# A change to a kernel

A Trainium2 kernel in raw Bass. Each change is traced through the code before it is run; then its result is given, and at the end why.

## The inputs

From the reference program:

~~~python
D_MODEL = 1024
BATCH = 1
SEQ = 512
DEPTH = 2
N_MIXERS = 2
N_POOL_GROUPS = 4
POOL_GROUP = D_MODEL // N_POOL_GROUPS
POOL_WINDOWS = (2, 4, 8, 16)
N_HEADS = 16
QK_NOPE = 64
QK_ROPE = 32
V_HEAD = 64
Q_LORA = D_MODEL // 4
KV_LORA = D_MODEL // 8
ROPE_THETA = 10000.0
D_FF = 11 * D_MODEL // 4
Q_BLOCK = 128
EPS = 1e-6
N_MOD = 9
N_POOL_LAYERS = (DEPTH + 1) // 2
N_MLA_LAYERS = DEPTH // 2
ATTN_SCALE = (QK_NOPE + QK_ROPE) ** -0.5
HEAD_DIM = 64
SB_HEADS = 8
SB_WIDTH = SB_HEADS * HEAD_DIM
NSA_HEADS = 8
NSA_KV_HEADS = 2
NSA_GROUP = NSA_HEADS // NSA_KV_HEADS
NSA_WIDTH = NSA_HEADS * HEAD_DIM
NSA_KV_WIDTH = NSA_KV_HEADS * HEAD_DIM
NSA_BRANCHES = 3
CMP_LEN = 32
CMP_STRIDE = 16
CMP_HIDDEN = 256
SEL_BLOCK = 64
SEL_TOP_N = 8
WINDOW = 512
NORM_EPS = 1e-6
FORCED_BONUS = 1e4
NEG_INF = -1e30
N_IN = 4 * SB_WIDTH + NSA_WIDTH + 6 * NSA_KV_WIDTH + NSA_BRANCHES * NSA_HEADS + NSA_WIDTH + 2 * D_MODEL
_drawn_inputs = setup_inputs
def setup_inputs(seed=0):
    out = dict(first_inputs(seed))
    for name, value in second_inputs(seed + 1).items():
        if name != "x":
            out[name + "_2"] = value
    return out
def setup_inputs(seed=0):
    import zlib
    import numpy as np
    out = dict(_drawn_inputs(seed))
    spreads = {}
    factors = {'pool_b': 3.956,
     'mla_q_norm': 6.183,
     'norm_g_2': 8.0,
     'q_norm_g_2': 8.0,
     'k_norm_g_2': 8.0,
     'cmp_pe_2': 8.0,
     'cmp_b1_2': 8.0}
    for name, (base, spread) in spreads.items():
        noise = np.random.default_rng([zlib.crc32(name.encode()), seed]).standard_normal(out[name].shape)
        drawn = base * np.exp(spread * noise) if base else spread * noise
        out[name] = __import__('jax').numpy.asarray(drawn.astype(out[name].dtype))
    for name, factor in factors.items():
        out[name] = (out[name] * factor).astype(out[name].dtype)
    return out
~~~

## The kernel

This version passes the check below. Parts that the changes do not touch are left out, as marked.

~~~python
from contextlib import ExitStack
import numpy as np
import concourse.bass as bass
from concourse import mybir
ALU = mybir.AluOpType
ACT = mybir.ActivationFunctionType
AXX = mybir.AxisListType.X
F32 = mybir.dt.float32
F32R = mybir.dt.float32r
I32 = mybir.dt.int32
P = 128
D = 1024
S = 512
# ... lines 14 to 17 left out
RAW, RING, LEAD = 2, 4, 2
PAIRS = (NF - 2) // 2
HALF = S // 2
HEADS = 16
EPS = 1e-6
ATTN_SCALE = 96 ** -0.5
# ... lines 24 to 30 left out
        self.sem, self.values, self.planned, self.given = sem, {}, 0, 0
# ... lines 32 to 39 left out
    def at(self, label):
        return self.values[label]
    def give(self, instruction, label):
        self.given += 1
        assert self.values[label] == self.given, (label, self.values[label], self.given)
        instruction.then_inc(self.sem, 1)
# ... lines 46 to 50 left out
        self.tile, self.sem, self.count, self.free = tile, sem, 0, None
# ... lines 52 to 56 left out
        self.engine, self.sem, self.n = engine, sem, 0
# ... lines 58 to 67 left out
        self.at, self.n = {}, 0
    def add(self, name, n):
        self.at[name] = self.n
# ... lines 71 to 80 left out
NCONSTR = 6
def kernel_program(nc, stream, ada, xT, params, consts, constsr, pool_band, mla_rope, rope_cst,
                   pos, w2, held, out, NU):
    col = param_columns()
    with ExitStack() as ctx:
        top = [(nc.sbuf_base + 63) // 64 * 64]
        def at(name, shape, dt=F32):
            size = 4 * int(np.prod(shape[1:]))
            made = nc.alloc_sbuf_tensor_at(name, shape, dt, offset=top[0])
            top[0] += (size + 31) // 32 * 32
            return made
# ... lines 92 to 178 left out
        psum = ctx.enter_context(nc.psum_tensor("psum", [P, 8, S], F32))
# ... lines 180 to 189 left out
        stage_loaded = sem("stage_loaded")
        hi_ready, lo_ready, lo_begun = sem("hi_ready"), sem("lo_ready"), sem("lo_begun")
# ... lines 192 to 196 left out
        prod = Signal(sem("products"))
        evac = Signal(sem("evacuated"))
# ... lines 199 to 211 left out
        part_hi = Signal(sem("part_hi"))
# ... lines 213 to 224 left out
        own = {}
        def bank(g):
            return psum[:, g % 4]
# ... lines 228 to 278 left out
        def plan_ffn(L):
# ... lines 280 to 296 left out
            for j in range(PAIRS):
# ... lines 298 to 311 left out
                plan_pair_load(L, j, "last", w, d + 3, u + 6, (lo_ready, u + 7))
# ... lines 313 to 330 left out
        def plan_pool(L):
            own[L, "u"], own[L, "g"] = cur.u, cur.g
            plan_pre(L)
            part_hi.plan((L, "band"))
# ... lines 335 to 351 left out
        def split_hi(act, u):
            if u >= own["units"]:
                return
            tile, ready, count = source[u]
            act.wait_ge(ready, count)
            if u >= RING:
                act.wait_ge(prod.sem, prod.at(("u", u - RING)))
            act.activation(w_hi[:, u % RING], tile, ACT.Copy,
                           scale=-1.0 if u in negated else 1.0).then_inc(hi_ready, 1)
        def split_lo(dve, u, early=False):
            if not early and (own["by_gpsimd"] <= u < own["ffn3", "u"] + LEAD or u >= own["by_gpsimd_2"] - LEAD):
                return
            if u == own["ffn3", "u"] + LEAD:
                dve.wait_ge(lo_ready, u)
            dve.wait_ge(hi_ready, u + 1)
            low = w_hi[:, u % RING].bitcast(F32)
            if u in negated:
                op = dve.scalar_tensor_tensor(out=w_lo[:, u % RING], in0=source[u][0], scalar=-1.0, in1=low,
                                              op0=ALU.mult, op1=ALU.subtract)
            else:
                op = dve.tensor_tensor(w_lo[:, u % RING], source[u][0], low, ALU.subtract)
            op.then_inc(lo_ready, 1)
        def low_gpsimd(pool, u):
            pool.wait_ge(hi_ready, u + 1)
            pool.tensor_tensor(w_lo[:, u % RING], source[u][0], w_hi[:, u % RING].bitcast(F32),
                               ALU.subtract).then_inc(lo_ready, 1)
        def lows_gpsimd(pool, first, end):
            pool.wait_ge(lo_ready, first)
# ... lines 380 to 394 left out
        def unit_blocks(u, blocks, width=P):
            s = u % RING
# ... lines 397 to 402 left out
        def dense_first(pe, L, u, g, units, lag=4):
            for k in range(NC + lag):
                if k < NC:
                    pe.wait_ge(h_ready.sem, h_ready.at((L, k)))
                for m in range(units):
# ... lines 408 to 410 left out
                    if c == 0:
                        pe.wait_ge(lo_ready, u + m + 1)
# ... lines 413 to 417 left out
        def dense(pe, u, g):
            pe.wait_ge(lo_ready, u + 1)
# ... lines 420 to 467 left out
        def pre_act(act, L, shift=None, between=None):
            for c in range(NC):
                act.wait_ge(scaled.sem, scaled.at((L, c)))
                if shift is None:
                    op = act.activation(h_hi[:, c], tb[:, c % 2], ACT.Copy)
                else:
                    op = act.activation(h_hi[:, c], tb[:, c % 2], ACT.Identity, bias=mod[:, shift, c:c + 1])
                part_hi.give(op, (L, c))
# ... lines 476 to 487 left out
        def low_dve(dve, L, c, shift):
            dve.wait_ge(part_hi.sem, part_hi.at((L, c)))
# ... lines 490 to 501 left out
        def pre_dve(dve, L, columns, shift=None):
# ... lines 503 to 508 left out
        def post_chunk_act(act, L, n, g, y, scale=1.0 / 32, bias=0.0):
# ... lines 510 to 588 left out
        def post_act(act, L, ahead):
# ... lines 590 to 592 left out
            if ahead is not None:
                split_hi(act, ahead)
            act.wait_ge(means.sem, means.at(F))
            roots.give(act.activation(stat[:, 3], stat[:, 0], ACT.Sqrt, bias=eps[:, 0:1]), (F, "s"))
            if ahead is not None:
                split_hi(act, ahead + 1)
        def post_dve(dve, own_order, L, y, after, columns, shift, ahead):
# ... lines 600 to 618 left out
            for c in range(NC):
# ... lines 620 to 631 left out
                if ahead is not None and c in (1, 3):
                    split_lo(dve, ahead + c // 2, early=True)
# ... lines 634 to 708 left out
        POST = {"ffn0": (gains(0, 0), 2, 0.5, "pool"), "pool": (gains(0, 1), 5, 1.0, "ffn1"),
                "ffn1": (gains(0, 2), 8, 0.5, "ffn2"), "ffn2": (gains(1, 0), 11, 0.5, "mla"),
                "mla": (gains(1, 1), 14, 1.0, "ffn3"), "ffn3": (gains(1, 2), 17, 0.5, ("hy", 0))}
        PRE = {"pool": (gains(0, 1), 3), "ffn1": (gains(0, 2), 6), "ffn2": (gains(1, 0), 9),
               "mla": (gains(1, 1), 12), "ffn3": (gains(1, 2), 15)}
# ... lines 714 to 759 left out
        def halves_of(tile, odd, second):
            return [tile[:, 2 * k + odd, HALF * second:HALF * second + HALF] for k in range(4)]
        def moving_h(odd, second):
            return list(zip(halves_of(h_hi, odd, second), halves_of(h_lo, odd, second)))
# ... lines 764 to 769 left out
        def pair_pe(pe, L, j):
            u = own[L, j]
            of_a, of_b, of_c = pair_banks(j)
            def product(r, b, moving, first):
                pe.wait_ge(lo_ready, u + r + 1)
# ... lines 775 to 808 left out
        def ffn_pe(pe, L):
# ... lines 810 to 823 left out
            for k in range(24):
                n, m = divmod(k, 3)
                ks = range(8 * m, min(8 * m + 8, NF))
                pe.wait_ge(lo_ready, u1 + k + 1)
# ... lines 828 to 842 left out
        def keep_act(act, L, j, name, r, until):
# ... lines 844 to 847 left out
            snap.give(act.activation(kept(name), psum[:, b], ACT.Copy), (L, j, name))
# ... lines 849 to 852 left out
        def a_hi_act(act, L, i):
# ... lines 854 to 858 left out
            a_hi_ready.give(act.activation(a_two_hi(i), a_two(i), ACT.Copy, scale=-1.0 if i else 1.0), (L, i))
# ... lines 860 to 864 left out
        def pair_act(act, L, j):
            u, final = own[L, j], j == PAIRS - 1
            split_hi(act, u + 3)
            keep_act(act, L, j, "p1", 0, "g1")
            split_hi(act, u + 4)
# ... lines 870 to 872 left out
            split_hi(act, u + 5)
# ... lines 874 to 876 left out
            split_hi(act, u + 6)
# ... lines 878 to 880 left out
            split_hi(act, u + 7)
# ... lines 882 to 884 left out
            split_hi(act, u + 8)
# ... lines 886 to 888 left out
            split_hi(act, u + 9)
# ... lines 890 to 893 left out
        def combine_hi_act(act, L, x):
            act.wait_ge(combined.sem, combined.at((L, x)))
            combined_hi.give(act.activation(t_hi[:, x], t_sum[:, x], ACT.Copy), (L, x))
        def ffn_act(act, L, shift):
# ... lines 898 to 901 left out
            if L == "ffn0":
                split_hi(act, u0 + 2)
                split_hi(act, u0 + 3)
# ... lines 905 to 907 left out
            for q in range(2):
                split_hi(act, u0 + 4 + q)
# ... lines 910 to 912 left out
            split_hi(act, u0 + 6)
# ... lines 914 to 918 left out
            for k in range(24):
                if k:
                    split_hi(act, u1 + k + LEAD)
# ... lines 922 to 988 left out
        def combine_dve(dve, L):
            even, odd = (h_full[:, side:NC:2] for side in range(2))
            first, second = slice(0, HALF), slice(HALF, S)
            dve.wait_ge(full.sem, full.at((L, NC - 1)))
            combined.give(dve.tensor_tensor(t_sum[:, U], even[:, :, first], even[:, :, second], ALU.subtract), (L, U))
# ... lines 994 to 996 left out
            combined.give(dve.tensor_tensor(t_sum[:, T2], t_sum[:, U], odd[:, :, second], ALU.add), (L, T2))
            combine_lo_dve(dve, L, U)
            combined.give(dve.tensor_tensor(t_sum[:, T3], odd[:, :, second], even[:, :, second], ALU.subtract), (L, T3))
# ... lines 1000 to 1092 left out
        def pool_pe(pe, L):
            u, g = own[L, "u"], own[L, "g"]
            for group in range(4):
                pair, half = divmod(group, 2)
                s = (u + pair) % RING
                pe.wait_ge(lo_ready, u + pair + 1)
# ... lines 1099 to 1134 left out
        def pool_act(act, L, before):
            act.wait_ge(x_ready.sem, x_ready.at((before, 0)))
            act.dma_start(band[:], pool_band).then_inc(stage_loaded, 16)
            pre_act(act, L, 3)
            u, g = own[L, "u"], own[L, "g"]
            for n in range(8):
                if n == 4:
                    act.wait_ge(stage_loaded, 16)
                    part_hi.give(act.activation(band_hi[:], band[:], ACT.Copy), (L, "band"))
                    split_hi(act, u + 2)
                    split_hi(act, u + 3)
                pair, t = divmod(n, 4)
                evac_split_act(act, g + n, z_hi[:, t, 512 * pair:512 * pair + 512])
# ... lines 1148 to 1152 left out
        def pool_dve(dve, own_order, L):
# ... lines 1154 to 1165 left out
            dve.wait_ge(part_hi.sem, part_hi.at((L, "band")))
# ... lines 1167 to 1184 left out
        def softmax_pe(pe, L, A, extra):
# ... lines 1186 to 1193 left out
            def turn(k):
# ... lines 1195 to 1198 left out
                elif A["bank7"] != "mla" and k == 1:
                    pe.wait_ge(std_ready.sem, std_ready.at(A["bank7"]))
                w = A["width"](t, i)
                n = -(-w // P)
                for b in range(n):
                    mm = pe.transpose(psum[:, 6 + k % 2, b * P:b * P + P],
                                      A["p"][:, k % 2, b * P:b * P + P], A["ident"])
                turned.give(mm, (L, k))
            if A["bank7"] != "mla":
# ... lines 1208 to 1216 stand in the diff
                    values_pe(pe, L, A, k // 4 - 1, A["parts"].get(k % 4, ()))
                if L == "mla":
                    turn(k)
                extra(pe, "pe", k, 1)
            values_pe(pe, L, A, A["tasks"] - 1, range(len(A["passes"])))
            extra(pe, "pe", last)
        def values_pe(pe, L, A, t, passes):
# ... lines 1224 to 1238 left out
        def softmax_act(act, L, A, extra):
            last = 4 * A["tasks"]
            def hi(k):
# ... lines 1242 to 1247 left out
                turned_hi.give(act.activation(
                    A["place"](0, t, rows, n, i),
                    psum[0:rows, 6 + k % 2, 0:n * P].rearrange("p (a n) -> p a n", n=P), ACT.Copy), (L, k))
            if A["bank7"] != "mla":
                extra(act, "act", -1)
            for k in range(last):
# ... lines 1254 to 1261 left out
                extra(act, "act", k, 0)
                if k:
                    hi(k - 1)
                extra(act, "act", k, 1)
            hi(last - 1)
            extra(act, "act", last)
        def softmax_dve(dve, order, L, A, extra):
# ... lines 1269 to 1296 left out
            if A["bank7"] != "mla":
                extra(dve, "dve", -1)
            maximum(0)
            for k in range(last):
                maximum(k + 1)
                scale(k)
                extra(dve, "dve", k, 0)
                if k:
                    lo(k - 1)
                extra(dve, "dve", k, 1)
            lo(last - 1)
            extra(dve, "dve", last)
# ... lines 1309 to 1315 left out
        def evac_split_act(act, g, hi, factor=1.0):
            act.wait_ge(prod.sem, prod.at(("g", g)))
            evac_hi.give(act.activation(hi, bank(g), ACT.Copy, scale=factor), g)
# ... lines 1319 to 1349 left out
        def plan_mla(L):
# ... lines 1351 to 1364 left out
            part_hi.plan((L, "zeros"))
            for c in range(2):
                scaled.plan((L, "cq", c))
                part_hi.plan((L, "cq", c))
                h_ready.plan((L, "cq", c))
            scaled.plan((L, "kv"))
            part_hi.plan((L, "kv"))
# ... lines 1372 to 1374 left out
            part_hi.plan((L, "rot", "k"))
# ... lines 1376 to 1383 left out
            for c in range(4):
                for signal in (sums, scaled, part_hi, h_ready):
# ... lines 1386 to 1432 left out
        def mla_scores(pe, t, i, dst):
            q, ev = slice(i * P, (i + 1) * P), own["mla", "events"]
# ... lines 1435 to 1439 left out
        def mla_free(pe, g, t):
            free_bank(pe, g)
            pe.wait_ge(evac.sem, evac.at(("g", own["mla", "events"]["v", t // 2])))
        mla_attention = {
# ... lines 1444 to 1452 left out
            "group": lambda t: (own["mla", "events"]["pv", t // 2], t % 2 == 0, t % 2 == 1,
                                bank(own["mla", "events"]["pv", t // 2])),
            "free": mla_free,
            "bank7": "mla",
# ... lines 1457 to 1459 left out
        def mla_extra(L):
            def product(pe, kind, p):
                g, u = own[L, "events"][kind, p], own[L, "unit_of"](kind, p)
                free_bank(pe, g)
                pe.wait_ge(lo_ready, u + 1)
# ... lines 1465 to 1480 left out
            def high(act, kind, p):
# ... lines 1482 to 1484 left out
                if kind == "v":
# ... lines 1486 to 1488 left out
                    evac_hi.give(act.activation(vt_hi[:, p % 2, :, 0:3:2, :], values_view(g), ACT.Copy), g)
                elif kind == "pv":
                    evac_split_act(act, g, on_hi[:, p])
                else:
                    act.wait_ge(prod.sem, prod.at(("g", g)))
                    for side, (rows, slot, hi, _) in enumerate(heads(kind, p)):
                        op = act.activation(hi[rows, slot], bank(g)[rows], ACT.Copy,
                                            scale=ATTN_SCALE if kind == "q" else 1.0)
                    evac_hi.give(op, g)
            def low(dve, kind, p):
# ... lines 1499 to 1506 left out
                else:
                    for rows, slot, hi, lo in heads(kind, p):
                        op = dve.scalar_tensor_tensor(out=lo[rows, slot], in0=bank(g)[rows],
                                                      scalar=ATTN_SCALE if kind == "q" else 1.0,
# ... lines 1511 to 1513 left out
            def run(eng, who, k, phase=0):
# ... lines 1515 to 1520 left out
                else:
                    t, i = divmod(k, 4)
                    p, at_ = t // 2, (t % 2, i)
                    if who == "act" and phase == 1 and k == 4 * 12 + 1:
                        split_hi(eng, own[L, "wo"])
# ... lines 1526 to 1555 left out
        def rotary(r):
            return ta[:, r] if r < 2 else turned_q[:, r - 2]
        def mla_pe(pe, L):
# ... lines 1559 to 1567 left out
            pe.wait_ge(stage_loaded, own[L, "loaded"])
# ... lines 1569 to 1572 left out
            pe.wait_ge(lo_ready, u + 1)
# ... lines 1574 to 1579 left out
            for r in range(4):
# ... lines 1581 to 1583 left out
                sums.give(pe.matmul(psum[:, ROTARY_BANKS[r % 2]], mconst[:], rotary(r), start=True, stop=True),
# ... lines 1585 to 1591 left out
            for n in range(NC):
                pe.wait_ge(lo_ready, u + n + 1)
# ... lines 1594 to 1607 left out
        def split_value_act(act, label, src, hi, factor=1.0):
            act.wait_ge(scaled.sem, scaled.at(label))
            part_hi.give(act.activation(hi, src, ACT.Copy, scale=factor), label)
        def split_value_dve(dve, label, src, hi, lo):
            dve.wait_ge(part_hi.sem, part_hi.at(label))
            h_ready.give(dve.tensor_tensor(lo, src, hi.bitcast(F32), ALU.subtract), label)
        def mla_act(act, order, L):
            u, g = own[L, "u"], own[L, "g"]
            def zeros(c):
                tile = (qt_hi, qt_lo, kt_hi, kt_lo)[c // 2]
                rows, first = ((slice(96, 128), 0), (slice(0, 32), 1))[c % 2]
                act.activation(tile[rows, first:4:2], ones[rows, 0:1].unsqueeze(2).broadcast_to((32, 2, S)), ACT.Copy, scale=0.0)
            pre_act(act, L, 12, between=zeros)
            for tile in (vt_hi, vt_lo):
                op = act.activation(tile[:, :, :, 1, :].rearrange("p a b n -> p (a b) n"),
                                    ones[:, 0:1].unsqueeze(2).broadcast_to((P, 8, 64)), ACT.Copy, scale=0.0)
            part_hi.give(op, (L, "zeros"))
            act.dma_start(mrope[:], mla_rope).then_inc(stage_loaded, 16)
            act.dma_start(mconst[:], consts[:, PERM32 * P:(PERM32 + 1) * P]).then_inc(stage_loaded, 16)
# ... lines 1627 to 1630 left out
            split_hi(act, u + 4)
# ... lines 1632 to 1638 left out
            for rows, first in ((slice(64, 96), 0), (slice(32, 64), 1)):
                op = act.activation(kt_hi[rows, first:4:2], tb[rows, 1:2].broadcast_to((32, 2, S)), ACT.Copy)
            part_hi.give(op, (L, "rot", "k"))
            u, g = u + 4, g + 4
            for k in range(1, 5):
                split_hi(act, u + k)
# ... lines 1645 to 1650 left out
            split_hi(act, u + 1)
            out_act(act, L, u, g, y_mla_block)
        def out_act(act, L, u, g, y):
            preload(act, ACT.Sqrt)
            for n in range(NC):
                split_hi(act, u + n + LEAD)
# ... lines 1657 to 1663 left out
        def mla_dve(dve, order, L):
# ... lines 1665 to 1676 left out
                scaled.give(dve.scalar_tensor_tensor(out=ta[:, c], in0=lat[:, c], scalar=par[:, qn + c:qn + c + 1],
                                                     in1=psum[:, 6], op0=ALU.mult, op1=ALU.mult), (L, "cq", c))
            dve.wait_ge(spread.sem, spread.at((L, "nkv")))
            scaled.give(dve.scalar_tensor_tensor(out=tb[:, 0], in0=lat[:, 2], scalar=par[:, kn:kn + 1],
                                                 in1=psum[:, 5], op0=ALU.mult, op1=ALU.mult), (L, "kv"))
            for c in range(2):
                split_value_dve(dve, (L, "cq", c), ta[:, c], cq_hi[:, c], cq_lo[:, c])
# ... lines 1684 to 1698 stand in the diff
                order.link(dve.tensor_tensor(tb[:, r % 2], rotary(r), mrope[:, 0], ALU.mult))
            def by_sine(r):
                dve.wait_ge(sums.sem, sums.at((L, "rot", r)))
                order.step(dve.tensor_tensor((std, rstd)[r % 2][:], psum[:, ROTARY_BANKS[r % 2]], mrope[:, 1],
                                             ALU.mult))
                scaled.give(dve.tensor_tensor(tb[:, r % 2], tb[:, r % 2], (std, rstd)[r % 2][:], ALU.add),
                            (L, "rot", r))
            for first in (0, 2):
# ... lines 1707 to 1710 left out
                if first == 2:
                    dve.wait_ge(part_hi.sem, part_hi.at((L, "zeros")))
# ... lines 1713 to 1728 left out
        ya_hi = at("ya_hi", [P, 4, S], F32R)
        ya_lo = at("ya_lo", [P, 4, S], F32R)
        crr = at("crr", [P, NCONSTR, P], F32R)
# ... lines 1732 to 1757 left out
        cload = at("cload", [P, NCONSTR, P])
# ... lines 1759 to 1826 left out
        gated = Signal(sem("merge_gates"))
        filled = Signal(sem("merge_products"))
        MERGE = []
        for pair in range(4):
            MERGE += [("ga", 2 * pair, 3 * pair), ("ga", 2 * pair + 1, 3 * pair + 1),
                      ("a", 2 * pair, 3 * pair + 2), ("a", 2 * pair + 1, 3 * pair + 2)]
        MERGE += [("gb", n, 12 + n) for n in range(NC)]
        MERGE_LENGTH = {"ga": 3 * NC, "gb": 3 * NC, "a": 3 * NC // 2}
        MERGE_FIRST = [0]
        for kind, _, _ in MERGE:
            MERGE_FIRST.append(MERGE_FIRST[-1] + MERGE_LENGTH[kind])
        MERGE_UNITS, MERGE_STEP = 20, MERGE_FIRST[-1] // 96
        def merge_at(x):
            f = max(f for f in range(len(MERGE)) if MERGE_FIRST[f] <= x)
# ... lines 1841 to 1849 left out
        G_N, G_Z, G_H, G_T, G_W = 8, (12, 14, 17, 20), (13, 15), (16, 19), (18, 21)
        B_UNITS, B_GROUPS, ITEMS = 23, 22, 6
        def plan_hybrid(l):
# ... lines 1853 to 1856 left out
            own[L, "loaded0"] = 16 * (stage_loads[0] + 3) if l == 0 else 16 * stage_loads[0]
# ... lines 1858 to 1862 left out
            if l == 0:
                part_hi.plan("crr")
# ... lines 1865 to 1885 left out
            for h in range(8):
                if h % 2 == 0:
                    prod.plan(("sb", L, h))
                else:
# ... lines 1890 to 1892 left out
                    part_hi.plan((L, "ya", h // 2))
                    h_ready.plan((L, "ya", h // 2))
                    own[L, "sbg", h // 2] = group()
            own[L, "ub"], own[L, "gb"] = cur.u, cur.g
            ub, gb = cur.u, cur.g
            cur.u, cur.g = ub + B_UNITS, gb + B_GROUPS
            def unit(p, *groups):
                prod.plan(("u", ub + p))
                for n in groups:
                    prod.values["g", gb + n] = prod.planned
            def product(n):
                prod.plan(("g", gb + n))
# ... lines 1905 to 1921 left out
            product(G_W[0])
# ... lines 1923 to 1926 left out
            product(G_W[1])
# ... lines 1928 to 1936 left out
            for n in (0, 1, *range(2, 8), *range(G_N, G_N + 4), G_Z[0], G_Z[1], G_H[0], G_T[0], G_Z[2], G_W[0],
                      G_H[1], G_T[1], G_Z[3], G_W[1]):
                evac.plan(("g", gb + n))
            for t in range(4):
                evac_hi.plan(gb + G_N + t)
            evac_hi.plan(gb + G_W[1])
# ... lines 1943 to 1945 left out
            part_hi.plan((L, "pick"), (L, "f", 0), (L, "f", 1), (L, "inv"))
# ... lines 1947 to 1953 left out
            for n in range(7):
                part_hi.plan((L, "rot", n))
# ... lines 1956 to 1959 left out
            def plan_values(t):
                if t % 3 == 2:
# ... lines 1962 to 1965 left out
                    if t % 6 == 5:
                        scaled.plan((L, "yz", t // 6))
                        part_hi.plan((L, "yb", t // 6))
# ... lines 1969 to 1972 left out
            for k in range(96):
                for f in merge_ends(k):
                    kind, i, unit = MERGE[f]
                    prod.plan(("f", L, f))
                    prod.values["u", own[L, "uf"] + unit] = prod.planned
                    (filled if kind == "a" else gated).plan((L, f))
# ... lines 1979 to 1982 left out
            for n in range(NC):
# ... lines 1984 to 1989 left out
                part_hi.plan((L, "mg", n))
# ... lines 1991 to 2001 left out
        def natural_pe(pe, u, g, per_unit, width, units_of, between=None):
            for m in range(units_of):
                if m and between is not None:
                    between(m)
                pe.wait_ge(lo_ready, u + m + 1)
                s = (u + m) % RING
# ... lines 2008 to 2037 left out
        def sb_pe(pe, L):
            def z(m):
# ... lines 2040 to 2047 left out
                for j, q, b, at_ in sb_blocks(L, m):
                    keys = slice(j * P, (j + 1) * P)
                    three_passes(pe, psum[:, b, at_:at_ + S - j * P],
                                 [(k_hi[:, h % 2, keys], k_lo[:, h % 2, keys])],
                                 [(ya_hi[:, h // 2, q], ya_lo[:, h // 2, q])],
                                 first=(at_ == 0), last=False, skip=True)
                    mm = pe.matmul(psum[:, b, at_:at_ + P], crr[:, R_IDENT], crr[:, R_STRICT_T], start=False,
                                   stop=True, skip_group_check=True)
                zs.give(mm, (L, m))
            def accumulate(m):
                pe.wait_ge(softplus.sem, softplus.at((L, m)))
                for j, q, b, at_ in sb_blocks(L, m):
                    for jj in range(j, 4):
                        dst = psum[:, b, at_ + (jj - j) * P:at_ + S - j * P]
                        for part in (sp_hi, sp_lo):
                            mm = pe.matmul(dst, crr[:, R_NEGTRI if jj == j else R_NEGONES],
# ... lines 2064 to 2127 left out
        def sb_out_act(act, L, p):
            act.wait_ge(evac.sem, evac.at(("g", own[L, "sbg", p])))
            part_hi.give(act.activation(ya_hi[:, p], rstd[:], ACT.Copy), (L, "ya", p))
        def sb_dve(dve, order, L):
# ... lines 2132 to 2157 left out
            def out(p, phase):
# ... lines 2159 to 2165 left out
                else:
                    dve.wait_ge(part_hi.sem, part_hi.at((L, "ya", p)))
                    h_ready.give(dve.tensor_tensor(ya_lo[:, p], rstd[:], ya_hi[:, p].bitcast(F32),
# ... lines 2169 to 2180 left out
        def nsa_attention(l):
# ... lines 2182 to 2184 left out
            def run(pe, t, i, dst):
                c, side, b = parts(t)
                if t == 2 and i == 0:
                    pe.wait_ge(h_ready.sem, h_ready.at((L, "rot", 6)))
                    pe.wait_ge(evac.sem, evac.at(("g", own[L, "gb"] + G_W[1])))
# ... lines 2190 to 2196 left out
                if b < 2:
                    return pe.matmul(dst[:, i * P:(i + 1) * P], crr[:, R_IDENT], crr[:, R_CAUSAL],
                                     start=False, stop=True, skip_group_check=True)
                return pe.matmul(dst, crr[:, R_IDENT], crr[:, R_NEG31, 32 * i:32 * i + 32],
# ... lines 2201 to 2228 left out
        def free_merge_bank(pe, L, f):
            if f >= 2:
                done = filled if MERGE[f - 2][0] == "a" else gated
                pe.wait_ge(done.sem, done.at((L, f - 2)))
        def merge_pe(pe, L, k):
            for x in range(MERGE_STEP * k, MERGE_STEP * (k + 1)):
                f, n = merge_at(x)
                kind, i, unit = MERGE[f]
                u, per = own[L, "uf"] + unit, MERGE_LENGTH[kind] // 3
                if n == 0:
                    pe.wait_ge(lo_ready, u + 1)
# ... lines 2240 to 2242 left out
                moving = ((ya_hi, ya_lo) if kind == "a" else (h_hi, h_lo))[mi][:, c]
# ... lines 2244 to 2247 left out
        def merge_ends(k):
            return [f for f in range(len(MERGE)) if (MERGE_FIRST[f + 1] - 1) // MERGE_STEP == k]
        def merge_act(act, L, k):
            for f in merge_ends(k - 1):
                kind, i, unit = MERGE[f]
# ... lines 2253 to 2255 left out
                if kind == "ga":
                    if i >= 2:
                        act.wait_ge(filled.sem, filled.at((L, MERGE.index(("a", i - 2, unit - i % 2 - 1)))))
# ... lines 2259 to 2261 left out
                gated.give(act.activation(dst, merge_bank(f), ACT.Tanh, scale=0.5), (L, f))
            for f in range(len(MERGE)):
                if MERGE_FIRST[f] // MERGE_STEP == k and (f == 0 or MERGE[f - 1][2] != MERGE[f][2]):
                    split_hi(act, own[L, "uf"] + MERGE[f][2] + LEAD)
        def merge_low_dve(dve, u, part):
# ... lines 2267 to 2270 left out
            op = dve.tensor_tensor(w_lo[:, u % RING, columns], source[u][0][:, columns],
                                   w_hi[:, u % RING, columns].bitcast(F32), ALU.subtract)
# ... lines 2273 to 2275 left out
            else:
                op.then_inc(lo_ready, 1)
        def merge_dve(dve, L, k):
            for f in merge_ends(k - 1):
                kind, i, unit = MERGE[f]
                if kind == "a":
                    dve.wait_ge(prod.sem, prod.at(("f", L, f)))
                    dve.wait_ge(gated.sem, gated.at((L, MERGE.index(("ga", i, unit - 2 + i % 2)))))
                    filled.give(dve.scalar_tensor_tensor(out=merged_a(i), in0=sq[:, i % 2], scalar=1.0,
                                                         in1=merge_bank(f), op0=ALU.add, op1=ALU.mult), (L, f))
            for f in range(len(MERGE)):
                if f == 0 or MERGE[f - 1][2] != MERGE[f][2]:
                    part = k - 1 - MERGE_FIRST[f] // MERGE_STEP
                    if part in (0, 1):
                        if f == 0 and part == 0:
                            dve.wait_ge(lo_ready, own[L, "uf"] + LEAD)
                        merge_low_dve(dve, own[L, "uf"] + MERGE[f][2] + LEAD, part)
        def nsa_extra(L):
            def copy_low_act(act, x):
# ... lines 2295 to 2298 left out
                evac_hi.give(act.activation(low_part[HALVES[x % 2], 0], sparse_out(x)[HALVES[1 - x % 2]], ACT.Copy), g)
# ... lines 2300 to 2309 left out
            def gated_high_act(act, c):
                act.wait_ge(scaled.sem, scaled.at((L, "yz", c)))
                part_hi.give(act.activation(nq_hi[:, c], rstd[:], ACT.Copy), (L, "yb", c))
            def gated_low_dve(dve, c):
                dve.wait_ge(part_hi.sem, part_hi.at((L, "yb", c)))
# ... lines 2315 to 2358 left out
        def item_act(act, l, n):
            L, g = ("hy", l), own[("hy", l), "gb"] + B_Q + n
# ... lines 2361 to 2364 left out
            sq_ready.give(act.activation(item(n)[0], bank(g), ACT.Copy, scale=item_gain(l, n)), (L, "n", n))
# ... lines 2366 to 2372 left out
        def item_cosine_dve(dve, l, n):
            L, g = ("hy", l), own[("hy", l), "gb"] + B_Q + n
# ... lines 2375 to 2386 left out
        def inverses_act(act, L):
            act.wait_ge(rstd_ready.sem, rstd_ready.at((L, "n")))
            part_hi.give(act.activation(inv_hi[0:2 * ITEMS], rstd[0:2 * ITEMS], ACT.Copy), (L, "inv"))
        def inverses_dve(dve, L):
            dve.wait_ge(std_ready.sem, std_ready.at((L, "n")))
            rstd_ready.give(dve.reciprocal(rstd[0:2 * ITEMS], std[0:2 * ITEMS]), (L, "n"))
            dve.wait_ge(part_hi.sem, part_hi.at((L, "inv")))
# ... lines 2394 to 2410 left out
        def item_hi_act(act, L, n):
            act.wait_ge(scaled.sem, scaled.at((L, "rot", n)))
            for rows, side in SIDES:
                if n < 4:
                    op = act.activation((nq_first, nq_second)[side][rows, n], item_scaled(n)[rows], ACT.Copy)
                    continue
                for half in (rows, OTHER[side]):
                    op = act.activation(keys_hi[half, side, n - 4], item_scaled(n)[rows], ACT.Copy)
            part_hi.give(op, (L, "rot", n))
        def item_lo_dve(dve, order, L, n):
            dve.wait_ge(part_hi.sem, part_hi.at((L, "rot", n)))
# ... lines 2422 to 2439 left out
        def key_square_act(act, l):
            L = ("hy", l)
            act.wait_ge(evac.sem, evac.at(("g", own[L, "gb"] + G_W[0])))
            sq_ready.give(act.activation(sq[:, 0, 0:32], kcf[:], ACT.Square), (L, "n", 6))
        def key_root_act(act, L):
            act.wait_ge(sums.sem, sums.at((L, "n", 6)))
            std_ready.give(act.activation(std[:, 0:32], psum[:, 7, 0:32], ACT.Sqrt, scale=1.0 / 64,
                                          bias=eps[:, 0:1]), (L, "n", 6))
# ... lines 2448 to 2467 left out
        def key_hi_act(act, L):
            act.wait_ge(scaled.sem, scaled.at((L, "rot", 6)))
            for rows, side in SIDES:
                op = act.activation(kc_hi[rows, side], tb[rows, 1, KEY["turned"]], ACT.Copy)
            part_hi.give(op, (L, "rot", 6))
        def key_lo_dve(dve, order, L):
            dve.wait_ge(part_hi.sem, part_hi.at((L, "rot", 6)))
# ... lines 2475 to 2480 left out
        def hybrid_pe(pe, l):
# ... lines 2482 to 2493 left out
            if l == 0:
                pe.wait_ge(part_hi.sem, part_hi.at("crr"))
                pe.wait_ge(stage_loaded, own[L, "loaded0"])
            pe.wait_ge(evac.sem, evac.at(("g", g + 15)))
            sb_pe(pe, L)
            u, g = own[L, "ub"], own[L, "gb"]
# ... lines 2500 to 2505 left out
            def hidden(kv, m):
# ... lines 2507 to 2511 left out
                pe.wait_ge(lo_ready, v + 1)
                ws = [tuple(w[:, v % RING, 256 * a:256 * a + 256] for w in (w_hi, w_lo)) for a in range(4)]
# ... lines 2514 to 2525 left out
            def compressed(kv):
                to = g + G_W[kv]
                pe.wait_ge(value.sem, value.at((L, "hid", kv)))
                pe.wait_ge(stage_loaded, own[L, "loaded1"])
# ... lines 2530 to 2566 left out
            pe.wait_ge(h_ready.sem, h_ready.at((L, "rot", ITEMS - 1)))
            softmax_pe(pe, L, attention, nsa_extra(L))
            u, g = own[L, "uc"], own[L, "gc"]
            early = -g % 4
            pe.wait_ge(evac.sem, evac.at(("g", own[L, "ng", 6])))
            pe.wait_ge(lo_ready, u + early // 2 + 1)
            def merged(n, chunks, first, last):
                blocks_of = [4 * (n % 2) + c for c in chunks]
# ... lines 2575 to 2585 stand in the diff
                    mm = merged(n, range(4), True, True)
                prod.give(mm, ("u", u + n // 2) if n % 2 else ("g", g + n))
            u, g = own[L, "ud"], own[L, "gd"]
            pe.wait_ge(lo_ready, u + 1)
            free_bank(pe, g)
            for k in range(NC):
                pe.wait_ge(h_ready.sem, h_ready.at((L, "mg", k)))
                mm = three_passes(pe, bank(g), unit_blocks(u, [k]), [(mg_hi[:, k], mg_lo(k))],
# ... lines 2594 to 2596 left out
            for n in range(1, NC):
                pe.wait_ge(lo_ready, u + n + 1)
# ... lines 2599 to 2603 left out
        def hybrid_act(act, order, l, before):
# ... lines 2605 to 2607 left out
            if l == 1:
                full_act(act, L, [(X[:, c], stream_ready(before, c)) for c in range(NC)])
                split_hi(act, u + 2)
                split_hi(act, u + 3)
            pre_act(act, L)
            act.wait_ge(*stream_ready(before, NC - 1))
            act.dma_start(held, X[:]).then_inc(x_held, 16)
            if l == 0:
# ... lines 2616 to 2628 stand in the diff
                act.wait_ge(prod.sem, prod.at(("g", g + c)))
# ... lines 2630 to 2638 stand in the diff
                    ACT.Copy), g + 8 + t)
            for c in range(4):
                split_hi(act, u + 12 + c + RING)
                act.wait_ge(evac.sem, evac.at(("g", g + 12 + c)))
                value.give(act.activation(za[:, c], za[:, c], ACT.Silu), (L, "za", c))
            sb_act(act, order, L)
            u, g = own[L, "ub"], own[L, "gb"]
            act.wait_ge(prod.sem, prod.at(("sb", L, 7)))
            act.wait_ge(evac.sem, evac.at(("g", g - 1)))
            act.dma_start(posi[:], pos).then_inc(stage_loaded, 16)
            act.dma_start(w2s[:], w2[l]).then_inc(stage_loaded, 16)
            act.dma_start(rc[:], rope_cst).then_inc(stage_loaded, 16)
# ... lines 2651 to 2662 left out
            def high(p):
                split_hi(act, u + p)
            part_hi.give(act.activation(pick[0:2 * ITEMS].rearrange("p (a b) -> p a b", b=64),
                                        ident[0:2 * ITEMS, 0:2 * ITEMS].unsqueeze(2).broadcast_to((2 * ITEMS, 2 * ITEMS, 64)),
                                        ACT.Copy), (L, "pick"))
# ... lines 2668 to 2690 left out
            for t in range(4):
                act.wait_ge(prod.sem, prod.at(("g", g + G_N + t)))
                evac_hi.give(act.activation(
                    nv[:, t, :, 0:4:3, :],
                    bank(g + G_N + t)[:, 0:256].rearrange("p (a b n) -> p a b n", a=2, b=2), ACT.Copy), g + G_N + t)
# ... lines 2696 to 2706 left out
            high(17)
            item_hi_act(act, L, 5)
            high(18)
            gate_hidden(1)
            high(19)
            high(20)
            hidden_silu(0)
# ... lines 2714 to 2723 stand in the diff
            act.wait_ge(prod.sem, prod.at(("g", g + G_W[1])))
            act.wait_ge(scaled.sem, scaled.at((L, "vc")))
            evac_hi.give(act.activation(vc[0:NCMP, 0:4:3, :],
                                        bank(g + G_W[1])[0:NCMP, 0:P].rearrange("p (a n) -> p a n", a=2),
                                        ACT.Copy), g + G_W[1])
            softmax_act(act, L, attention, nsa_extra(L))
            act.dma_start(X[:], held).then_inc(x_back, 16)
            u = own[L, "uc"]
            for n in range(NC):
                if n % 2 == 0:
                    split_hi(act, u + n // 2 + LEAD)
# ... lines 2735 to 2737 left out
            for n in range(NC):
                split_hi(act, u + n + LEAD)
        def tables_dve(dve, order, L):
            a, t = flat(ta, TAB), flat(pn, TAB)
            dve.wait_ge(stage_loaded, own[L, "loaded1"])
# ... lines 2743 to 2766 left out
        def hybrid_dve(dve, order, l):
# ... lines 2768 to 2776 left out
            for c in range(8):
                split_lo(dve, u + c + LEAD)
                if c < 4:
                    rows, side = SIDES[c % 2]
                    if l == 0 and c == 2:
                        dve.wait_ge(part_hi.sem, part_hi.at("crr"))
                    order.link(dve.memset(ka[rows, :, 1 - c // 2, 1 - side].bitcast(F32), 0.0))
                    evac_split_dve(dve, g + c, ya_hi[:, c], ya_lo[:, c], 0.125)
# ... lines 2785 to 2805 left out
            u, g = own[L, "ub"], own[L, "gb"]
# ... lines 2807 to 2890 left out
            dve.wait_ge(prod.sem, prod.at(("g", g + G_W[0])))
            evac.give(dve.tensor_copy(kcf[:, 0:NCMP], bank(g + G_W[0])[:, 0:NCMP]), ("g", g + G_W[0]))
# ... lines 2893 to 2898 left out
            dve.wait_ge(evac_hi.sem, evac_hi.at(g + G_W[1]))
            evac.give(dve.tensor_tensor(
                vc[0:NCMP, 1:3, :], bank(g + G_W[1])[0:NCMP, 0:P].rearrange("p (a n) -> p a n", a=2),
                vc[0:NCMP, 0:4:3, :].bitcast(F32), ALU.subtract), ("g", g + G_W[1]))
# ... lines 2903 to 2905 left out
            def merge_lo(n):
                dve.wait_ge(part_hi.sem, part_hi.at((L, "mg", n)))
# ... lines 2908 to 2933 left out
        plan_mla("mla")
# ... lines 2935 to 2940 left out
        own["by_gpsimd"] = own["mla", "u"] + 2 * LEAD
# ... lines 2942 to 2944 left out
        def _(sp):
# ... lines 2946 to 2956 left out
            for u in range(own["mla", "u"], own["ffn3", "u"]):
                if u == own["mla", "wo"] + 2:
                    rope_sp(sp, "mla")
# ... lines 2960 to 2990 left out
        def _(pe):
# ... lines 2992 to 2996 left out
            mla_pe(pe, "mla")
# ... lines 2998 to 3001 left out
        def _(act):
# ... lines 3003 to 3009 left out
            split_hi(act, 0)
            split_hi(act, 1)
# ... lines 3012 to 3015 left out
            mla_act(act, order, "mla")
# ... lines 3017 to 3020 left out
        def _(dve):
# ... lines 3022 to 3030 left out
            dve.wait_ge(lo_ready, 2)
# ... lines 3032 to 3035 left out
            mla_dve(dve, order, "mla")
# ... lines 3037 to 3039 left out
def mla_units(units, blocks, w_in, w_uq, w_uk, w_uv, w_o):
    f = np.float32
    rotary = np.tile(w_in[:, 384:416], (1, 4))
    latents = blocks(np.concatenate([w_in[:, :384], rotary], 1))
# ... lines 3044 to 3123 left out
def kernel(x, c, ada_w, ada_b, norm_g, ffn_w_in, ffn_w_out, pool_w, pool_b, pool_scale, mla_w_in,
# ... lines 3125 to 3141 left out
    def ffn_units(layer, sub):
# ... lines 3143 to 3148 left out
        second = np.concatenate([units(down[n]) for n in range(NC)])
        return [first, *pairs, second]
# ... lines 3151 to 3186 left out
~~~

## The check

Each version is built for the chip and then run in the instruction-level simulator with its race detector on. The run must end, and the outputs must be finite and agree with the reference within bounds. A version can fail by a data race, a semaphore race, a deadlock, NaN or inf, wrong values, a read of memory that it has not written, or a refusal by the build. The simulator fills memory that was never written with NaN and refuses most reads of bytes that still belong to an earlier tile.

## Change 1, to the kernel above

~~~diff
--- before.py
+++ after.py
@@ -1208,9 +1208,13 @@
                 extra(pe, "pe", -1)
             do_scores(0)
             do_scores(1)
+            if L != "mla":
+                pe.wait_ge(evac.sem, evac.at(("g", own[L, "gb"] + G_W[1])))
+                extra(pe, "pe", 0, 0)
             for k in range(last):
                 do_scores(k + 2)
-                extra(pe, "pe", k, 0)
+                if L == "mla" or k:
+                    extra(pe, "pe", k, 0)
                 if L != "mla":
                     turn(k)
                 if k >= 4 and k % 4:
@@ -1684,15 +1688,15 @@
             split_value_dve(dve, (L, "kv"), tb[:, 0], kv_hi[:], kv_lo[:])
             dve.wait_ge(stage_loaded, own[L, "loaded"])
             rotate_dve(dve, order, (L, "rot", "k"), lat[:, 3], mrope[:, 0], mrope[:, 1], psum[:, 4], tb[:, 1])
+            u, g = u + 4, g + 4
+            for r in range(4):
+                dve.wait_ge(prod.sem, prod.at(("g", g + r)))
+                evac.give(dve.tensor_scalar(rotary(r), bank(g + r), ATTN_SCALE, None, ALU.mult), ("g", g + r))
             dve.wait_ge(part_hi.sem, part_hi.at((L, "rot", "k")))
             for rows, first in ((slice(64, 96), 0), (slice(32, 64), 1)):
                 op = dve.tensor_tensor(kt_lo[rows, first:4:2], tb[rows, 1:2].broadcast_to((32, 2, S)),
                                        kt_hi[rows, first:4:2].bitcast(F32), ALU.subtract)
             h_ready.give(op, (L, "rot", "k"))
-            u, g = u + 4, g + 4
-            for r in range(4):
-                dve.wait_ge(prod.sem, prod.at(("g", g + r)))
-                evac.give(dve.tensor_scalar(rotary(r), bank(g + r), ATTN_SCALE, None, ALU.mult), ("g", g + r))
             def by_cosine(r):
                 dve.wait_ge(evac.sem, evac.at(("g", g + r)))
                 dve.wait_ge(h_ready.sem, h_ready.at((L, "rot", r - 2 if r >= 2 else "k")))
@@ -2575,11 +2579,14 @@
                 return three_passes(pe, bank(g + n), unit_blocks(u + n // 2, blocks_of), chunks_of(nq_hi, nq_lo, chunks),
                                     first=first, last=last, skip=True)
             merged(early, range(3), True, False)
+            second = (2 - g) % 4
+            pe.wait_ge(gated.sem, gated.at((L, len(MERGE) - 1)))
+            pe.wait_ge(lo_ready, u + second // 2 + 1)
+            merged(second, range(3), True, False)
             pe.wait_ge(h_ready.sem, h_ready.at((L, "yb", 3)))
-            pe.wait_ge(gated.sem, gated.at((L, len(MERGE) - 1)))
             for n in range(NC):
                 pe.wait_ge(lo_ready, u + n // 2 + 1)
-                if n == early:
+                if n in (early, second):
                     mm = merged(n, [3], False, True)
                 else:
                     free_bank(pe, g + n)
@@ -2616,13 +2623,14 @@
                 for k, c in enumerate((ONES64, PERM64)):
                     act.dma_start(crf[:, k], consts[:, c * P:(c + 1) * P]).then_inc(stage_loaded, 16)
                 act.dma_start(cload[:].rearrange("p a n -> p (a n)"), constsr).then_inc(stage_loaded, 16)
-            if l == 0:
-                act.wait_ge(stage_loaded, own[L, "loaded0"])
-                part_hi.give(act.activation(crr[:], cload[:], ACT.Copy), "crr")
             for c in range(8):
+                if c < 4:
+                    evac_split_act(act, g + c, ya_hi[:, c], 0.125)
+                if c == 1 and l == 0:
+                    act.wait_ge(stage_loaded, own[L, "loaded0"])
+                    part_hi.give(act.activation(crr[:], cload[:], ACT.Copy), "crr")
                 split_hi(act, u + c + RING)
                 if c < 4:
-                    evac_split_act(act, g + c, ya_hi[:, c], 0.125)
                     continue
                 if c == 6:
                     act.wait_ge(x_held, 16 * (l + 1))
@@ -2630,9 +2638,11 @@
                 for rows, side in SIDES:
                     op = act.activation(sb_keys(c - 4)[0][rows, side], bank(g + c)[rows], ACT.Copy)
                 evac_hi.give(op, g + c)
-            for m in range(4):
+            for m in range(3):
                 split_hi(act, u + 8 + m + RING)
             for t in range(4):
+                if t == 3:
+                    split_hi(act, u + 11 + RING)
                 act.wait_ge(prod.sem, prod.at(("g", g + 8 + t)))
                 evac_hi.give(act.activation(
                     va_hi[:, t, :, 0:3:2, :], bank(g + 8 + t).rearrange("p (a b n) -> p a b n", a=4, b=2),
@@ -2714,10 +2724,10 @@
             high(21)
             high(22)
             gate_hidden(2)
+            key_square_act(act, l)
             high(23)
-            key_square_act(act, l)
+            key_root_act(act, L)
             high(24)
-            key_root_act(act, L)
             hidden_silu(1)
             gate_hidden(3)
             key_hi_act(act, L)
~~~

### Trace

1. Hunks in order.
 - Hunk 1, `softmax_pe`: for L other than "mla", a PE wait on evac `G_W[1]`, then `extra(pe, "pe", 0, 0)` ahead of the loop, so ahead of `do_scores(2)`.
 - Hunk 2, `mla_dve`: four evacuations into `rotary(r)` move ahead of the `kt_lo` writes. Signals evac and h_ready.
 - Hunk 3, `hybrid_pe` merge: a second group starts early on chunks 0 to 2; the gated wait moves ahead of it and the ("yb", 3) wait stays ahead of the loop.
 - Hunk 4, `hybrid_act`: the `crr` copy moves behind evac_split of c = 0 and 1; evac_split goes ahead of `split_hi(u + c + RING)`.
 - Hunk 5: `split_hi(u + 15)` moves from before t = 0 to before t = 3.
 - Hunk 6: `key_square_act` goes ahead of `high(23)`, `key_root_act` ahead of `high(24)`.

2. Hunk 1, work done by the moved call. `MERGE_FIRST[-1]` is 4·(24+24+12+12) + 8·24 = 480, so `MERGE_STEP` is 5. If the extra at (0, 0) is `merge_pe(0)`, it issues x = 0..4 of f = 0. The first merge end is (24-1)//5 = 4, so no prod give falls at k = 0 and the label order is intact. At k = 0 the loop skips its copy; at k = 1, 50 and 95 the call stays in place. The body of the nsa `run` is left out.

3. Hunk 1, bank. Is the merge bank free before `do_scores(2)`? `free_merge_bank` waits only for f >= 2. The new line `pe.wait_ge(evac.sem, evac.at(("g", own[L, "gb"] + G_W[1])))` names the last evacuation in the plan's B list. One Signal counts gives in order, so earlier B evacuations are covered. DVE's give waits for `evac_hi` of `G_W[1]`, which ACT issues directly before `softmax_act`, so earlier ACT and DVE work is behind that chain.

4. Hunk 1, cycle. Can that evacuation need PE beyond this point? It needs prod `G_W[1]`, from `compressed`, a local function of `hybrid_pe` used before `softmax_pe`, and ("vc") from DVE. Both precede the softmax code. Scores 0 and 1 are already issued. Merge also needs `lo_ready` for unit uf. `merge_act` splits unit + LEAD, so uf and uf+1 are the earlier `high(23)` and `high(24)`, both before `softmax_act`. No cycle appears.

5. Hunk 2, buffers. `rotary(0)` and `rotary(1)` are `ta[:, 0]` and `ta[:, 1]`. Old readers are ACT's cq splits and DVE's `split_value_dve`. The latter waits for part_hi ("cq", c) and gives h_ready ("cq", c); the moved loop's wait on prod follows PE's product of the cq operands, which takes both, so both readers are finished. `kt_lo` reads `tb[:, 1]`, which the moved code does not write. `by_cosine` overwrites tb and still waits for h_ready "k" when r < 2. The storage of `turned_q` is left out, but its old writes already came after the same DVE `rotate_dve`.

6. Hunk 2, cycle. Does prod g+4+r need ("rot", "k") on h_ready? The rotary q product takes cq operands, whose h_ready gives stand earlier. Its unit u+4 gets its high half from ACT's `split_hi(act, u + 4)`, printed before the `kt_hi` copies, and its low from GpSimd, since `by_gpsimd` is u + 4. The ACT `kt_hi` copy needs only scaled ("rot", "k"), given by DVE before the moved loop. Evac and h_ready are separate Signals, each keeping its own order. `tensor_scalar` from PSUM into SBUF is unchanged and legal on VectorE. Some PE lines there are left out; no printed line closes a cycle.

7. Hunk 3, numbers. early = -g mod 4 lies on bank 0 and second = (2-g) mod 4 on bank 2. For g mod 4 = 0, 1, 2, 3 the pairs are (0,2), (3,1), (2,0), (1,3). They are distinct and below 4, so each is its bank's first use in this stage. The loop finishes both with `merged(n, [3], False, True)`, without a new start. Different banks hold the two open groups, so by the Trainium skill's PSUM page one `first_mm` cannot clear the other's bits.

8. Hunk 3, who held bank 2? Bank 0 was already claimed after evac ("ng", 6). The final "ng" evacuation, reached through ("yb", 3), is no longer ahead of `second`. Is bank 2 one of its banks? `free_merge_bank` uses f-2, so merges alternate over two banks; the wait for `len(MERGE) - 1` covers f = 22 and 23 through in-order gives. If even outputs lie on bank 0, the odd ones lie on another, and bank 2 belongs to the merges. That fits the printed waits, but the definition of `merge_bank` is left out, so this remains the least visible access.

9. Hunk 3, operands. Chunks 0 to 2 of nq were already read by `early` at an earlier point. The unit is u + second//2, at most u+1. MERGE's last unit is 19, so `split_hi` and `merge_low_dve` reach uf+21, which is uc+1 if uc is uf+20. Its f = 23 starts at x = 456, k = 91, and the low parts follow at k = 92 and 93, within the softmax loop. The `lo_ready` wait names that unit. ACT's last gated give comes in the extra at 96 and needs no later PE product.

10. Hunk 4, counts and cycle. Between `pre_act` and "crr" only evac_hi and hi_ready are newly given, so part_hi order holds. ACT at c = 0 waits prod g, at c = 1 prod g+1. PE needs lows u to u+3 for these, whose high halves ACT makes before this loop. PE waits for "crr" only before `sb_pe`. DVE waits for it at c = 2, after evacuations 0 and 1; ACT gives it at c = 1 right after evac_hi g+1. For c = 2 DVE's `split_lo` returns; GpSimd makes the low of u+4 from the high given at ACT c = 0. The chain moves forward.

11. Hunk 4, aliasing. Formerly DVE reached `ya_lo[:, 0]` and the c = 1 memset only after an ACT give behind the copy; that order is gone. Does `cload` (6·128·4 = 3072 bytes) share them? The c = 2 wait guards `ka[..., 0, ...]`, consistent with cload at the front of ka. With 2048-byte rows it would cover [0,0,0] and half of [0,0,1], while c = 0 and 1 touch index 1. `ya_hi`, `ya_lo` and `crr` are allocated one after another. The reset of top before `cload` is left out, so no printed line shows an overlap with ya.

12. Hunk 5. `split_hi(u + 15)` waits for prod u+11. The v products use units 8 to 11 and need no high of unit 15. hi_ready order stays 12, 13, 14, 15, then u+16 in the za loop. GpSimd may meet unit 15 later, but prod g+8 to g+10 are given by PE regardless.

13. Hunk 6. `key_square_act` waits for evac `G_W[0]`. Could DVE first need high ub+23? `merge_dve` opens with `dve.wait_ge(lo_ready, own[L, "uf"] + LEAD)`, a handover wait, so another engine makes the lows before it, and `split_lo` returns in the by_gpsimd_2 range. All 23 B units have highs after `high(22)`, so PE can reach `G_W[0]` and the key sums. sq_ready and std_ready keep their order, since `high` gives neither.

14. Weighing. No printed line produces a cycle, a wrong count or an unordered access. The riskiest new access is `merged(second, ...)` on bank 2 before ("yb", 3); the moved wait for `gated.at((L, len(MERGE) - 1))` appears to close it. Next come the looser order of cload against ka, closed by the c == 2 wait, and the key waits of hunk 6. The forecast is a pass, with a data race as the main remainder.

Verdict before the run: it passes the check (chance of passing: 84 in 100).

### Result

The version passed the check.

## Why change 1 passed

A near version failed with a data race:

~~~text
PsumBankConflict: PSUM bank conflict (core 0): PE WRITE(psum) and the earlier DVE READ(psum) both use PSUM bank 2, partitions 0-31, and nothing orders them: the earlier instruction is DVE instruction #2779 and engine PE is only synchronized with DVE instructions through #2778.
Prior Instruction I-32011 : DVE TensorCopy wait:S[products]>=641 out=[dt.float32@zb_147_set+1536:[[2048, 128], [1, 512]]] in=[dt.float32@psum_set+1024:[[4096, 128], [1, 512]]]  update:S[evacuated]++1
[cut]
~~~

From that version to this one:

~~~diff
--- before.py
+++ after.py
@@ -1210,4 +1210,5 @@
             do_scores(1)
             if L != "mla":
+                pe.wait_ge(evac.sem, evac.at(("g", own[L, "gb"] + G_W[1])))
                 extra(pe, "pe", 0, 0)
             for k in range(last):
~~~

The easiest break is the first hunk. It puts the PE call `extra(pe, "pe", 0, 0)` ahead of `do_scores(2)`, so PE writes PSUM sooner, and `free_merge_bank` waits only `if f >= 2`. Merge 0 therefore has no bank wait of its own.

The line that keeps it right is `pe.wait_ge(evac.sem, evac.at(("g", own[L, "gb"] + G_W[1])))`. `G_W[1]` is the last evacuation planned in the B list, and `give` asserts that gives follow the plan, so reaching its count covers every earlier B evacuation by DVE.

The near version differs only by lacking that wait. Its message shows a DVE TensorCopy reading all 512 columns of bank 2 into zb and updating `evacuated`, while PE is synchronized only through #2778 and the reader is #2779. The PE write is likely merge 0's first matmul, since the message does not name it.

The deciding rule, that a PE write must be ordered after another engine's read of the same bank and partitions, comes from the message; the Trainium skill's PSUM page states the same hazard for bank and quadrant. Before the change the call stood behind `do_scores(2)`. A G_W[1] wait stands in the nsa `run` under `if t == 2 and i == 0`, but the printed `k // 4 - 1` points to four scores per task, so that wait belongs to `do_scores(8)`, behind the old call, and cannot have protected it. The old protection is more likely a wait inside `do_scores(2)` on later DVE or ACT work, whose lines are not printed.

On a chip. No chip run of this version is shown, and a pass in the simulator leaves that open.

The trace in hindsight. The forecast was right. Step 3 decided it: it asked whether the merge bank is free, and closed this with the added G_W[1] wait and in-order gives, which is what the near version's message confirms. The recounts hold: 4·72 + 192 = 480, step 5, first end at k = 4, last merge from x = 456 at k = 91, its low parts at 92 and 93, and the four bank pairs of step 7. Steps 2, 6, 8, 9 and 11 leaned on left-out lines: the nsa extra, PE's rotary lines, `merge_bank`, the value of uc and the placement of cload. The pass settles those doubts for the simulator only. Step 14 ranked `merged(second, ...)` as riskiest; the near run shows the danger at the earlier call.

To carry over. When a PE call that writes PSUM moves ahead of other PE work, look for the bank-free wait it used to stand behind; if its own guard skips the first uses, as `if f >= 2` does, check that an explicit wait covers the last evacuation of the previous stage.
